# A change to a kernel

A Trainium2 kernel in raw Bass. Each change is traced through the code before it is run; then its result is given, and at the end why.

## The inputs

From the reference program:

~~~python
D_MODEL = 1024
BATCH = 1
SEQ = 256
DEPTH = 1
HEAD_DIM = 64
N_HEADS_FOX = 8
N_HEADS_MOBA = 8
FOX_WIDTH = N_HEADS_FOX * HEAD_DIM
MOBA_WIDTH = N_HEADS_MOBA * HEAD_DIM
MIX_WIDTH = FOX_WIDTH + MOBA_WIDTH
IN_WIDTH = 3 * FOX_WIDTH + 3 * MOBA_WIDTH + N_HEADS_FOX
Q_BLOCK = 128
MOBA_BLOCK = 256
MOBA_TOPK = 3
MOBA_Q_CHUNK = 64
NUM_BUCKETS = 32
MAX_DISTANCE = 128
N_EXPERTS = 32
TOP_K = 4
D_EXPERT = D_MODEL
SWIGLU_LIMIT = 7.0
SWIGLU_ALPHA = 1.702
EXPERT_ROW_BLOCK = 128
RMS_EPS = 1e-6
DEPTH_2 = 2
GRID_W = 64
A_HEADS = 8
A_KV_HEADS = 2
A_GROUPS = A_HEADS // A_KV_HEADS
ROPE_THETA = 10000.0
POOL_WINDOWS = (2, 4, 8, 16)
POOL_GROUP = 128
POOL_WIDTH = POOL_GROUP * len(POOL_WINDOWS)
C_HEADS = 8
NA_ROWS = 8
NA_COLS = 16
A_Q = A_HEADS * HEAD_DIM
A_KV = A_KV_HEADS * HEAD_DIM
C_W = C_HEADS * HEAD_DIM
N_BRANCH = 3
BRANCH_WIDTH = 512
IN_WIDTHS = (A_Q, A_KV, A_KV, POOL_WIDTH, C_W, C_W, C_W, N_BRANCH * D_MODEL)
D_IN = sum(IN_WIDTHS)
D_FF = 2816
CONV_W = 3
def setup_inputs(seed=0):
    out = dict(first_inputs(seed))
    for name, value in second_inputs(seed + 1).items():
        if name != "x":
            out[name + "_2"] = value
    return out
def setup_inputs(seed=0):
    import zlib
    import numpy as np
    out = dict(_drawn_inputs(seed))
    spreads = {}
    factors = {'g_post_ffn': 2.857,
     'b_gate_up': 8.0,
     'b_down': 8.0,
     'qk_norm_q_2': 5.612,
     'qk_norm_k_2': 5.384,
     'conv_b_2': 5.023}
    for name, (base, spread) in spreads.items():
        noise = np.random.default_rng([zlib.crc32(name.encode()), seed]).standard_normal(out[name].shape)
        drawn = base * np.exp(spread * noise) if base else spread * noise
        out[name] = jnp.asarray(drawn.astype(out[name].dtype))
    for name, factor in factors.items():
        out[name] = (out[name] * factor).astype(out[name].dtype)
    return out
~~~

## The kernel

This version passes the check below. Parts that the changes do not touch are left out, as marked.

~~~python
import math
import concourse.bass as bass
import numpy as np
from concourse import mybir
from contextlib import ExitStack
F32 = mybir.dt.float32
F32R = mybir.dt.float32r
I32 = mybir.dt.int32
U32 = mybir.dt.uint32
ALU = mybir.AluOpType
ACT = mybir.ActivationFunctionType
AX_X = mybir.AxisListType.X
P = 128
T = 256
TT = T // P
D = 1024
KC = D // P
UNIT = 2048
HEADS, DH = 8, 64
# ... lines 20 to 26 left out
RING = 6
RING_L = 3
HALVES = 2
MOE_UNITS = 12
STAGED = 6
AHEAD_UNTIL = 28
EXPERTS, TOPK = 32, 4
CAP = 64
# ... lines 35 to 40 left out
GRID_W, GRID_H = 64, T // 64
# ... lines 42 to 46 left out
FT = D_FF // P
# ... lines 48 to 51 left out
COLUMNS = 220
# ... lines 53 to 57 left out
def shape_tables():
    parts = {}
# ... lines 60 to 71 left out
    bands = []
# ... lines 73 to 90 left out
    parts["numbers"] = np.tile(np.arange(T), (P, 1))
    parts["fold"] = np.tile(np.eye(EXPERTS), (P // EXPERTS, 1))
# ... lines 93 to 117 left out
def halves_slots():
# ... lines 119 to 122 left out
    slots, owner, holds = {}, {}, {}
    for l in range(LAYERS):
        for u in SPLIT:
            slot = slot_of(l, u)
# ... lines 127 to 137 stand in the diff
        held_by[u] = of_slot[-1] if of_slot else None
        of_slot.append(u)
        turns[u] = len(of_slot)
    return order, slots, turns, held_by
# ... lines 142 to 144 left out
    def bank(self, name):
        if self.at % 8 == self.held:
            self.at += 1
        b = self.at % 8
        self.at += 1
        self.jobs[name] = [b, self.uses[b], 0]
        self.uses[b] += 1
    def tile(self, name):
        self.bank(name)
        self.tiles += 1
        self.jobs[name][2] = self.tiles
# ... lines 156 to 159 left out
    def attention(self, s, after_scores, after=None):
        for tt in range(TT):
# ... lines 162 to 168 left out
IN1 = [f"{n}{i}" for n in ("qa", "ka", "va", "qb", "kb", "vb") for i in range(2)]
# ... lines 170 to 185 left out
def plan_first():
    p = Plan()
    p.tile("cond")
    def ada_units(r, n):
        if f"ada{r}" not in p.jobs:
            p.bank(f"ada{r}")
        for k in range(n):
            p.unit(f"ada{r}")
# ... lines 194 to 211 stand in the diff
    project(IN1[2:6])
    p.attention("a", lambda: project(IN1[6:]))
    def two_modulations():
        ada_units(1, KC)
        ada_units(2, KC // 2)
        p.held = p.jobs["ada2"][0]
        ada_rows(1)
# ... lines 219 to 233 left out
def plan_layer():
# ... lines 235 to 239 left out
    def project_wide(names):
        for n in names:
            parts = [n + part for part in "ab"]
# ... lines 243 to 293 left out
        self.engine, self.semaphore, self.base, self.n = engine, semaphore, 0, 0
# ... lines 295 to 299 left out
        self.before, self.per_turn = (self.base + self.n if i is not None else 0), per_turn
# ... lines 301 to 304 left out
def build(nc, x_in, c_in, w_ada, b_ada, g_pre_mix, g_post_mix, w_in, b_forget, rel_bias, w_out, g_pre_ffn,
# ... lines 306 to 309 left out
    JF, JL = first.jobs, layer.jobs
    N_UNITS, N_TILES = layer.units, layer.tiles
    with ExitStack() as ctx:
        def sb(name, width, dt=F32, parts=P):
            return ctx.enter_context(nc.sbuf_tensor(name, [parts, width], dt))
        def sem(name):
            return ctx.enter_context(nc.semaphore(name))
# ... lines 317 to 323 left out
        with nc.sbuf_tensor("ring_low", [P, MOE_UNITS * UNIT], F32R) as ring_r:
            pass
        ring = sb("ring", MOE_UNITS * UNIT)
        with nc.sbuf_tensor("hT_hi", [P, KC * T], F32R) as hT_hi_t:
            pass
        hT_t = sb("hT", KC * T)
        hT = hT_t[:, :].rearrange("p (k t) -> p k t", k=KC)
# ... lines 331 to 336 stand in the diff
            pass
        with nc.sbuf_tensor("gated_lo_rest", [P, 12 * T], F32R) as gated_lo_rest_t:
            pass
        mixT_t = sb("mixT", 12 * T)
        mixT = mixT_t[:, :].rearrange("p (c t) -> p c t", c=12)
        with nc.sbuf_tensor("qkv_low", [P, 6 * 1024], F32R) as qkv_r:
            pass
        qkv = sb("qkv", 6 * 1024)
        with nc.sbuf_tensor("consts_low", [P, shape_table.shape[1]], F32R) as consts_r:
            pass
        consts = sb("consts", shape_table.shape[1])
        side = sb("side", 2048)
# ... lines 349 to 352 left out
        def const(name, parts=slice(0, P)):
            a, n = table_at[name]
            return consts[parts, a:a + n]
        def scratch(at, n):
            return ring[:, RING * UNIT + at:RING * UNIT + at + n]
        used = [0]
        def little(n):
            a = used[0]
            used[0] += n
            return small[:, a:a + n]
        def by_tile(a):
            return a.rearrange("p (t e) -> p t e", t=TT)
        ident, ones = const("ident"), const("ones")
        causal, bands = by_tile(const("causal")), const("bands").rearrange("p (s g t) -> p s g t", s=TT, g=4)
        eps, meansq, root, rstd, halves = little(1), little(TT), little(TT), little(TT), little(4)
        top, negtop, total, scale = (little(TT * HEADS) for _ in range(4))
# ... lines 369 to 374 left out
        modrows = [probs_t[:, 2048:2560], qkv[:, 0:512], qkv[:, 512:1024]]
        tables = scratch(4096, 4096).rearrange("p (t h k) -> p t h k", t=TT, h=HEADS)
        turned = scratch(8192, HEADS * (T + P)).rearrange("p (h q) -> p h q", h=HEADS)
        gpre_m, gpost_m, gpre_f, gpost_f = (scratch(1024 * i, 1024) for i in range(4))
        gate_m, gain_f, shift_f, gate_f = gpost_m, gpre_f, gpre_m, mixT_t[:, 2048:3072]
        hT1_hi, mix_lo = (gated_lo_rest_t[:, 0:KC * T].rearrange("p (k t) -> p k t", k=KC) for _ in range(2))
        bands_from, bands_n = table_at["bands"]
        hT1_lo = consts_r[:, bands_from:bands_from + bands_n].rearrange("p (k t) -> p k t", k=KC)
# ... lines 383 to 395 stand in the diff
        with nc.sbuf_tensor("pick_low", [P, KC * EXPERTS], F32R) as pick_r:
            pass
        wrt = sb("wrt", KC * EXPERTS)[:, :].rearrange("p (k e) -> p k e", k=KC)
        brt, logits = little(EXPERTS), by_tile(little(TT * EXPERTS))
        best, bestf, gate4 = (by_tile(little(TT * n)) for n in (8, 8, TOPK))
        gsum = little(TT)
        gates_te, chosen, place = (by_tile(little(TT * EXPERTS)) for _ in range(3))
        nblk, ends, starts = (little(1)[0:EXPERTS, :] for _ in range(3))
        blkpos = by_tile(little(TT * (BLOCKS + 1)))
# ... lines 405 to 443 left out
        slots = numbers[:, 0:CAP]
# ... lines 445 to 464 left out
        def gated_lo(c, n=None):
            part, at_ = (low_1, c) if c < FT - 12 else (low_2, c - (FT - 12))
# ... lines 467 to 478 left out
        columns, next_columns = sb("columns", COLUMNS), sb("next_columns", COLUMNS)
# ... lines 480 to 487 left out
        neighbours = nc.dram_tensor("neighbours", (LAYERS, P, TT, HEADS, T), F32, kind="Internal").ap()
        banks = [ctx.enter_context(nc.psum_tensor(f"bank{b}", [P, 512], F32)) for b in range(8)]
        consts_in, bada_in, gpre_in, small_in, x_in_sem = sem("consts_in"), sem("bada_in"), sem("gpre_in"), sem("small_in"), sem("x_in")
        columns_in, forget_in = sem("columns_in"), sem("forget_in")
# ... lines 492 to 498 stand in the diff
        bands_in, pick_ready = sem("bands_in"), sem("pick_ready")
        landed_l = [sem(f"landed_l{s}") for s in range(RING_L)]
        high_done, low_done, hT_high = (sem(n) for n in ("high_done", "low_done", "hT_high"))
        unit_done, tile_done = sem("unit_done"), sem("tile_done")
        unit_done_l, tile_done_l = sem("unit_done_l"), sem("tile_done_l")
        bank_free = [sem(f"bank_free{b}") for b in range(8)]
        bank_free_l = [sem(f"bank_free_l{b}") for b in range(8)]
        dve_own, act_own, pool_own = sem("dve_own"), sem("act_own"), sem("pool_own")
        negmax_ready, exp_done, prob_ready = (sem(n) for n in ("negmax_ready", "exp_done", "prob_ready"))
        squares, means, roots = sem("squares"), sem("means"), sem("roots")
        h_ready, fox_ready, scan_in, log_in = sem("h_ready"), sem("fox_ready"), sem("scan_in"), sem("log_in")
        table_out, rpb_out, table_in, x_mid = sem("table_out"), sem("rpb_out"), sem("table_in"), sem("x_mid")
        gates_in, gates_exp, route_ready = sem("gates_in"), sem("gates_exp"), sem("route_ready")
        bias_in = sem("bias_in")
        moe_used = [sem(f"moe_used{s}") for s in range(MOE_UNITS)]
        sel_ready, gathered, xrow_ready, xg_turned, xg_ready = (sem(n) for n in ("sel_ready", "gathered", "xrow_ready", "xg_turned", "xg_ready"))
        begins_ready, in_slot_ready, slots_filled, slots_ready, sums_clear = (
            sem(n) for n in ("begins_ready", "in_slot_ready", "slots_filled", "slots_ready", "sums_clear"))
        bias_high, bias_ready, y_high = sem("bias_high"), sem("bias_ready"), sem("y_high")
        clamped, sig_ready, act_ready, act_turned, actT_ready = (sem(n) for n in ("clamped", "sig_ready", "act_ready", "act_turned", "actT_ready"))
        y_ready, moe_done, tile_rows = sem("y_ready"), sem("moe_done"), sem("tile_rows")
        layer_in, params_in, gpost_in = sem("layer_in"), sem("params_in"), sem("gpost_in")
        bias_l_in, bias_masked = sem("bias_l_in"), sem("bias_masked")
        mixed_high, mixed_low, summed, low_copied, gated = (
            sem(n) for n in ("mixed_high", "mixed_low", "summed", "low_copied", "gated"))
        merged_sum, merged_high, hT_chunk = sem("merged_sum"), sem("merged_high"), sem("hT_chunk")
        qk_means, rope_ready, branch_ready, gated_ready = sem("qk_means"), sem("rope_ready"), sem("branch_ready"), sem("gated_ready")
        conv_in, conv_ready, gelu_ready = sem("conv_in"), sem("conv_ready"), sem("gelu_ready")
        out_done, cond_in, bdown_in, neighbours_out = (sem(n) for n in ("out_done", "cond_in", "bdown_in", "neighbours_out"))
# ... lines 528 to 543 left out
        def emptied(name):
            return bank_free[JF[name][0]], JF[name][1] + 1
        def emptied_l(name, l):
            b, use, _ = JL[name]
# ... lines 548 to 554 left out
        def unit_at(slot):
            return ring[:, slot * UNIT:(slot + 1) * UNIT]
# ... lines 557 to 559 left out
            return low_done, l * len(SPLIT) + (SPLIT.index(u) + 1)
        def split_halves(u, l):
            return halves_of[half_slot[l, u]]
        def first_landed(u):
# ... lines 564 to 574 stand in the diff
        def _(sp):
            w_in_v = w_in[0].rearrange("(k p) n -> p k n", p=P)
            w_out_v = w_out[0].rearrange("(k p) n -> p k n", p=P)
            sources = [w_ada[0, P * k:P * k + P, 0:UNIT] for k in range(KC)]
            sources += [w_in_v[:, :, 256 * u:256 * u + 256] for u in range(len(IN1))]
            sources += [w_ada[0, P * k:P * k + P, UNIT:2 * UNIT] for k in range(KC)]
            ada2 = [w_ada[0, P * k:P * k + P, 2 * UNIT:3 * UNIT] for k in range(KC)]
            out_sources = [w_out_v[:, 2 * u:2 * u + 2, :] for u in range(OUT_UNITS)]
            sources += ada2[:KC // 2] + out_sources[:2] + ada2[KC // 2:] + out_sources[2:]
            for u in first_order:
# ... lines 585 to 587 left out
                if first_held[u] is not None:
                    sp.wait_ge(unit_done, first_held[u] + 1)
                elif u == 26:
                    sp.wait_ge(unit_done, KC + len(IN1))
# ... lines 592 to 597 left out
                sp.dma_start(shape, source).then_inc(landed[first_slot[u]], 16)
# ... lines 599 to 602 left out
            def load_unit(e, u):
                if u < KC:
                    sp.dma_start(unit_at(u), hidden_rows(e)[:, u, :]).then_inc(landed_moe[u], 16)
                else:
                    wdn = w_down[0, bass.ds(e, 1)].rearrange("e (v p c) n -> (e p) v (c n)", p=P, c=2)
                    sp.dma_start(unit_at(u), wdn[:, u - KC, :]).then_inc(landed_moe[u], 16)
# ... lines 609 to 617 left out
                    load_staged(e, u)
            sp.wait_ge(*full("bturn7"))
            for u in (0, 1):
                load_staged(1, u)
# ... lines 622 to 637 stand in the diff
            for u in (6, 7):
                load_unit(0, u)
            sp.wait_ge(*full("logits4"))
            load_staged(1, 2)
            sp.wait_ge(*emptied("list"))
# ... lines 643 to 685 left out
        def _(pe):
            seen = Seen()
# ... lines 688 to 695 left out
            def take(name):
                b, use, _ = (JF if state["l"] is None else JL)[name]
                bank_emptied(b, use)
                return banks[b]
            def read(*names):
                jobs, last = JF if state["l"] is None else JL, {}
                for n in names:
                    b, use, _ = jobs[n]
                    last[b] = max(use + 1, last.get(b, 0))
                for b, times in last.items():
                    bank_emptied(b, times)
            def tile(last):
                last.then_inc(tile_done if state["l"] is None else tile_done_l, 1)
            def next_unit():
                u = state["unit"]
                state["unit"] += 1
                if state["l"] is None:
                    pe.wait_ge(*first_landed(u))
# ... lines 714 to 716 left out
            def used(last):
                last.then_inc(unit_done if state["l"] is None else unit_done_l, 1)
            def turn_tile(prefix, tt, shifted=()):
                if shifted:
                    read(*shifted)
                else:
                    pe.wait_ge(h_ready, seen(h_ready))
                for g in range(2):
                    b = take(f"{prefix}{2 * tt + g}")
                    for kk in range(4):
                        c = (4 * g + kk) * P
                        last = pe.transpose(b[:, kk * P:kk * P + P], htok[:, tt, c:c + P], ident)
                    tile(last)
            def next_halves(k):
                state["unit"] += 1
                return unit_halves(k, state["unit"] - 1)
            def unit_halves(k, u):
                if state["l"] is None:
                    pe.wait_ge(low_first, SPLIT_1.index(u) + 1)
                else:
                    pe.wait_ge(*low_half_done(u, state["l"]))
                return [a.rearrange("p (k n) -> p k n", k=k)
# ... lines 739 to 747 stand in the diff
                for i in range(2):
                    for k in range(KC):
                        last = split_product(b[:, i * T:i * T + T], [a[:, k, i * P:i * P + P] for a in w_halves],
                                             [a[:, k, :] for a in hT_halves()], k == 0, k == KC - 1)
                used(last)
            def split_project(name):
                b, w_halves = take(name), next_halves(KC)
# ... lines 755 to 757 left out
            def split_project_tile(b, w_halves, tt, groups=()):
                for k in range(KC):
                    if groups and k % 4 < 3:
                        pe.wait_ge(hT_chunk, seen(hT_chunk))
# ... lines 762 to 766 left out
            def wide_project_T(name):
                w_high, w_low = next_halves(KC)
                for i, part in enumerate("ab"):
                    b = take(name + part)
                    rows = slice(i * P, i * P + P)
                    for k in range(KC):
                        pe.matmul(b[:, :].rearrange("p (h t) -> p h t", h=2), w_high[:, k, rows], hT_both[:, :, k, :],
                                  start=(k == 0), stop=False, skip_group_check=True)
                        last = pe.matmul(b[:, T:2 * T], w_low[:, k, rows], hT_hi[:, k, :], start=False, stop=(k == KC - 1),
                                         skip_group_check=True)
# ... lines 777 to 789 left out
            def split_rows_by_tile(bs, rows, units, await_rows, chunks):
                w_halves = {}
# ... lines 792 to 806 left out
            def split_rows_product(name, rows, chunks, await_rows, by_tile=0):
                bs = [take(f"{name}{j}") for j in range(4)]
                for u in range(chunks // 2):
# ... lines 810 to 813 left out
                    w_halves = next_halves(2)
# ... lines 815 to 839 left out
            def values(s, value):
                for tt in range(TT):
                    pe.wait_ge(prob_ready, seen(prob_ready))
# ... lines 843 to 854 left out
                for p in range(PAIRS):
# ... lines 856 to 858 left out
                    for c in range(TT):
                        for h in pair:
                            o = DH * (h % 2)
                            if causal_only:
                                last = pe.matmul(b[o:o + DH, c * P:T], value(h, c), turned[:, h, c * T:c * T + T - c * P],
                                                 start=(c == 0), stop=(c == TT - 1), skip_group_check=True)
                            else:
                                last = pe.matmul(b[o:o + DH, 0:T], value(h, c), turned_l[:, h, c, :], start=(c == 0),
                                                 stop=(c == TT - 1))
# ... lines 868 to 874 stand in the diff
                    take(f"ada{r}")
                    for j in range(4):
                        pe.matmul(b[32 * j:32 * j + 32, :], pick12[:, 4 * r + j, :], bada, start=True, stop=False)
                for k in ks:
                    weights = first_unit(next_unit())
                    for j in range(4):
                        last = pe.matmul(b[32 * j:32 * j + 32, :], condrep[:, k, :],
                                         weights[:, 512 * j:512 * j + 512], start=False, stop=(k == KC - 1))
                    used(last)
            def ada_rows(r):
                read(f"ada{r}")
# ... lines 886 to 914 stand in the diff
                    last = pe.matmul(b[o:o + DH, 0:T], wfdup[:, k, :], hT[:, k, :], start=(k == 0), stop=(k == KC - 1))
            tile(last)
            project_set(IN1[2:6])
            read(*IN1[0:6])
# ... lines 919 to 1092 left out
            for l in range(LAYERS):
# ... lines 1094 to 1136 left out
                for u in range(6):
                    bs, w_halves = [take(f"branch{u}{i}") for i in range(2)], next_halves(4)
# ... lines 1139 to 1166 left out
        def _(dve):
            own, seen = Chain(dve, dve_own), Seen()
            state = dict(l=None)
            def await_full(name):
                dve.wait_ge(*(full(name) if state["l"] is None else full_l(name, state["l"])))
            def await_own(name):
                dve.wait_ge(*(emptied(name) if state["l"] is None else emptied_l(name, state["l"])))
            def leave(last, name):
                job, free = (JF, bank_free) if state["l"] is None else (JL, bank_free_l)
                last.then_inc(free[job[name][0]], 1)
            def bank(name):
                return banks[(JF if state["l"] is None else JL)[name][0]]
# ... lines 1179 to 1191 left out
            def normalise(between=lambda: None):
                for tt in range(TT):
# ... lines 1194 to 1197 left out
                    dve.tensor_tensor(probs[:, tt, :, 0:n], probs[:, tt, :, 0:n],
                                      scale[:, r].unsqueeze(2).broadcast_to([P, HEADS, n]), ALU.mult).then_inc(prob_ready, 1)
                    if tt == 0:
                        between()
            def row_scale():
                dve.wait_ge(roots, seen(roots))
                own(dve.reciprocal(rstd, root))
# ... lines 1205 to 1207 left out
            def weighted(tt, sources, gate, done):
                for half in range(2):
                    columns_ = slice(512 * half, 512 * half + 512)
                    dve.wait_ge(squares, seen(squares))
                    if half == 1:
                        dve.tensor_tensor(meansq[:, tt:tt + 1], halves[:, 2 * tt:2 * tt + 1],
                                          halves[:, 2 * tt + 1:2 * tt + 2], ALU.add).then_inc(means, 1)
                    done(dve.tensor_tensor(htok[:, tt, columns_], sources[half], gate[:, columns_], ALU.mult), half)
            def tile_rstd(tt):
                dve.wait_ge(roots, seen(roots))
                own(dve.reciprocal(rstd[:, tt:tt + 1], root[:, tt:tt + 1]))
            def layer_rows(prefix, tt, gate):
                if tt == 0:
                    dve.wait_ge(tile_rows, seen(tile_rows))
                else:
                    await_full(f"{prefix}3")
                names = [f"{prefix}{2 * tt + half}" for half in range(2)]
                weighted(tt, [bank(n)[:, :] for n in names], gate, lambda last, half: leave(last, names[half]))
            def layer_scaled(prefix, tt, signal):
                tile_rstd(tt)
                await_own(f"{prefix}{2 * tt + 1}")
                scaled(tt).then_inc(signal, 1)
            dve.memset(eps, EPS)
            dve.memset(zeros, 0.0)
            dve.memset(wfdup, 0.0)
# ... lines 1233 to 1240 stand in the diff
                ada_rows(r, 0, takes)
            def ada_rows(r, first_row, takes):
                for j, what in enumerate(takes, first_row):
                    n, half = f"mod{4 * r + j}", slice(512 * (j % 2), 512 * (j % 2) + 512)
                    await_full(n)
                    leave(what(bank(n)[:, :], half), n)
            def shift(to):
                return lambda row, half: dve.tensor_copy(to[:, half], row)
            def gain(to, g):
                return lambda row, half: dve.scalar_tensor_tensor(out=to[:, half], in0=row, scalar=1.0,
                                                                  in1=g[:, half], op0=ALU.add, op1=ALU.mult)
            def gate(to, g):
# ... lines 1253 to 1300 stand in the diff
                last = dve.tensor_copy(wfdup[:, :, group], wf)
            last.then_inc(forget_in, 1)
            first_low(2, 3)
            await_full("forget")
            leave(dve.tensor_scalar(fz, bank("forget")[0:FOX_ROWS, 0:T], bforget[0:FOX_ROWS, :], None, ALU.add),
                  "forget")
            await_own("forget")
            dve.scalar_tensor_tensor(out=fa, in0=fz, scalar=-1.0, in1=fz, op0=ALU.mult, op1=ALU.max)\
# ... lines 1309 to 1527 left out
            for l in range(LAYERS):
# ... lines 1529 to 1624 left out
                for u in range(BRANCH_UNITS):
                    for i in range(2):
                        n, c = f"branch{u}{i}", 4 * (u % 2) + 2 * i
                        await_full(n)
                        part = gates[u // 2][:, c:c + 2, :]
# ... lines 1630 to 1669 left out
        def _(act):
            own, seen = Chain(act, act_own), Seen()
            state = dict(l=None)
            def await_full(name):
                act.wait_ge(*(full(name) if state["l"] is None else full_l(name, state["l"])))
            def bank(name):
                return banks[(JF if state["l"] is None else JL)[name][0]]
            def leave(last, name):
                job, free = (JF, bank_free) if state["l"] is None else (JL, bank_free_l)
                last.then_inc(free[job[name][0]], 1)
# ... lines 1680 to 1700 left out
            def take_root():
                act.activation(root, meansq, ACT.Sqrt, bias=eps).then_inc(roots, 1)
# ... lines 1703 to 1708 left out
            def tile_root(tt):
                act.activation(root[:, tt:tt + 1], meansq[:, tt:tt + 1], ACT.Sqrt, bias=eps).then_inc(roots, 1)
            def squares_of(tt, sources):
                to = htok[:, tt, :] if state["l"] is None else squared[tt][0]
# ... lines 1713 to 1715 left out
            def layer_squares(prefix, tt):
                if tt == 0:
                    act.wait_ge(tile_rows, seen(tile_rows))
                else:
                    await_full(f"{prefix}3")
                squares_of(tt, [bank(f"{prefix}{2 * tt + half}")[:, :] for half in range(2)])
            def post_root(tt):
                act.wait_ge(means, seen(means))
                tile_root(tt)
            def pre_root(tt, signal):
                act.wait_ge(signal, seen(signal))
                to = qkv[:, 2048 + 1024 * tt:3072 + 1024 * tt] if state["l"] is None else squared[tt][1]
# ... lines 1728 to 1737 stand in the diff
            act.wait_ge(cleared, 1)
            square_x()
            def first_high(*numbers):
                for n in numbers:
                    u = SPLIT_1[n]
                    if HALVES <= n < len(IN1):
                        act.wait_ge(unit_done, SPLIT_1[n - HALVES] + 1)
# ... lines 1745 to 1754 stand in the diff
                    i = int(n[-1])
                    to = views[n[:-1]]
                    if n[0] == "v":
                        copy(n, to[:, :, 256 * i:256 * i + 256])
                    else:
                        copy(n, to[:, 2 * i:2 * i + 2, :], scale=QK_SCALE if n[0] == "q" else 1.0)
            for i in range(2):
                first_high(i + HALVES)
                projections([IN1[i]], proj1)
# ... lines 1764 to 1766 left out
            act.activation(fe, fe, ACT.Ln, bias=ones[0:FOX_ROWS, 0:1]).then_inc(scan_in, 1)
# ... lines 1768 to 1777 left out
            def turn_and_out_high(s, between=()):
# ... lines 1779 to 1781 left out
                for p in range(PAIRS):
                    await_full(f"{s}out{p}")
# ... lines 1784 to 1826 left out
            def rows_high(i):
                act.wait_ge(down_done, i + 1)
                for half in range(2):
                    here = slice(CAP * half, CAP * half + CAP)
                    last = act.activation(y_halves[here, half, :], banks[6][here, :], ACT.Copy,
                                          scale=slot_gate[here, bass.ds(i, 1)])
# ... lines 1833 to 1844 left out
            def turn_high(prefix, tt, column, groups=(0, 1)):
                tokens = slice(P * tt, P * tt + P)
                for g in groups:
                    n = f"{prefix}{2 * tt + g}"
                    await_full(n)
                    for kk in range(4):
                        k = 4 * g + kk
                        last = act.activation(hT_hi[:, k, tokens], bank(n)[:, kk * P:kk * P + P], ACT.Copy,
                                              scale=column[:, k:k + 1])
# ... lines 1854 to 1862 left out
            for l in range(LAYERS):
# ... lines 1864 to 1927 left out
                for i in range(12):
# ... lines 1929 to 1933 left out
                    parts = [gates[f // KC][:, f % KC, :] for f in (2 * i, 2 * i + 1)]
# ... lines 1935 to 1974 left out
                for c in range(UPAIRS):
                    if c >= 2:
                        act.wait_ge(conv_ready, l * (UPAIRS - 1) + (c - 1))
                    for half, name in enumerate(("val", "gate")):
                        n = f"{name}{c}"
                        j = 2 * c + half
                        if j < 3:
                            await_full(n)
                        else:
                            copy_low(n, lambda m: conv[j % 4][:, m, :])
                            take_high(l, FIRST_UP + j + 3)
                            act.wait_ge(summed, seen(summed))
                        for m in range(2):
                            f = FT * half + 2 * c + m
                            last = act.activation(conv[j % 4][:, m, :], up_part(bank, j, m), ACT.Identity, scale=tap(l, 44, f),
                                                  bias=c_bias[:, f:f + 1])
# ... lines 1991 to 2000 left out
        def _(pool):
# ... lines 2002 to 2004 left out
            for layer_ in range(LAYERS):
# ... lines 2006 to 2008 left out
                         ((0, 44), 1, conv_rows[88:132, :]), ((44, 88), 1, along(conv_b, layer_)),
                         ((88, 92), 1, along(pool_scale, layer_))]
                assert len(loads) == COLUMNS_IN
                for rows, i, source in loads:
                    pool.dma_start(params[slice(*rows), layer_, i, :], source).then_inc(columns_in, 16)
            pool.wait_ge(cleared, 1)
            pool.wait_ge(unit_done, KC - 2)
            early = sum(table_at[n][1] for n in ("ident", "ones", "picks"))
            w_f = w_in[0].rearrange("(k p) n -> p k n", p=P)[:, :, 6 * MIX:6 * MIX + HEADS]
            masks, rest = slice(early, bands_from), slice(bands_from + bands_n, shape_table.shape[1])
            loads = [(consts[:, masks], shape_table[:, masks]), (consts[:, rest], shape_table[:, rest]),
                     (wf, w_f), (rel33[0:BUCKETS, :], rel_bias),
                     *[(bforget[group, :], b_forget[0].rearrange("(h a) -> h a", a=1)) for group in fox_groups]]
# ... lines 2022 to 2030 stand in the diff
            pool.wait_ge(table_out, 16)
            pool.dma_start(distances.rearrange("q h d -> q (h d)"),
                           distance_rows.rearrange("h d -> (h d)").partition_broadcast(P)).then_inc(table_out, 16)
# ... lines 2034 to 2043 left out
            for to, source in loads:
                pool.dma_start(to, source).then_inc(vectors_in, 16)
# ... lines 2046 to 2050 left out
            for layer_ in range(LAYERS):
                for r in range(GRID_H):
                    for rk in range(GRID_H):
                        start = layer_ * GRID_W * pitch + (rk - r + NA_ROWS - 1) * RPB_ROW + NA_COLS - 1
                        source = bass.AP(rpb_copies.tensor, start, [[pitch - 1, GRID_W], [RPB_HEAD, HEADS], [1, GRID_W]])
                        to = neighbours[layer_, GRID_W * (r % 2):GRID_W * (r % 2) + GRID_W, r // 2, :,
                                        GRID_W * rk:GRID_W * rk + GRID_W]
                        pool.dma_start(to, source).then_inc(neighbours_out, 16)
            pool.wait_ge(h_ready, 3)
# ... lines 2060 to 2063 left out
            pool.tensor_tensor(bias_halves[1], brows, bias_halves[0].bitcast(F32), ALU.subtract).then_inc(bias_ready, 1)
            def pick_rows(rows):
                pool.tensor_copy(pick_r[:, 0:4 * CAP].rearrange("p (r s) -> p r s", r=4),
                                 ident[:, rows].unsqueeze(2).broadcast_to([P, 4, CAP])).then_inc(pick_ready, 1)
# ... lines 2068 to 2088 left out
            for l in range(LAYERS):
# ... lines 2090 to 2111 left out
                for c in range(UPAIRS):
                    pool.wait_ge(gelu_ready, l * UPAIRS + (c + 1))
                    value, gate = conv[2 * (c % 2)], conv[2 * (c % 2) + 1]
                    high = gated_hi[:, 2 * c:2 * c + 2, :]
# ... lines 2116 to 2137 left out
~~~

## The check

Each version is built for the chip and then run in the instruction-level simulator with its race detector on. The run must end, and the outputs must be finite and agree with the reference within bounds. A version can fail by a data race, a semaphore race, a deadlock, NaN or inf, wrong values, a read of memory that it has not written, or a refusal by the build. The simulator fills memory that was never written with NaN and refuses most reads of bytes that still belong to an earlier tile. The race detector takes semaphore waits and drains, with what follows from them, as order. Queue order serves between TensorE's matmuls and transposes, except in the row-tile case below; on another engine it does not order a compute instruction's write after an earlier compute instruction's read, whatever the distance. It also counts as data races, when nothing orders them, two engines on one PSUM bank and 32-partition quadrant, reads included; two matmuls from different row tiles of one tiling mode into one bank and quadrant; and two Pool instructions in which different Q7 cores both read or both write the same 16 partitions, the cores being counted from each operand's start partition. A wait on an engine's compute instruction covers its earlier compute instructions. Most reads of SBUF or PSUM bytes last written under another tensor's name are refused, padding included.

## Change 1, to the kernel above

~~~diff
--- before.py
+++ after.py
@@ -127,11 +127,13 @@
             owner[l, u], slots[l, u], holds[slot] = holds.get(slot), slot, (l, u)
     return slots, owner
 def first_slots():
-    at_bands, at_qkv, at_side, at_htok = range(RING, RING + 4)
+    at_bands, at_qkv, at_side, at_htok, at_tables, at_tables_2, at_probs, at_values = range(RING, RING + 8)
     order = [*range(FIRST_OUT_1 + 2), *OUT_1[2:], *range(FIRST_OUT_1 + 2, LAST_OUT_1)]
-    slots = {u: u % RING for u in range(26)}
-    slots.update({26: at_bands, 27: at_qkv, 28: at_side, 29: at_htok, 30: 2, 31: 3, 32: 4, 33: 5, 38: 0, 39: 1,
-                  34: 2, 35: 3, 36: at_bands, 37: at_side})
+    slots = {u: u for u in range(RING)}
+    slots.update({6: at_tables, 7: at_tables_2, 8: at_probs, 9: at_values})
+    slots.update({u: (u - 10) % RING for u in range(10, 26)})
+    slots.update({26: at_bands, 27: at_qkv, 28: at_side, 29: at_htok, 30: 4, 31: 5, 32: 0, 33: 1, 38: 2, 39: 3,
+                  34: 4, 35: 5, 36: at_bands, 37: at_side})
     turns, held_by, holds = {}, {}, {}
     for u in order:
         of_slot = holds.setdefault(slots[u], [])
@@ -194,18 +196,17 @@
     def ada_rows(r):
         for j in row_order(r):
             p.tile(f"mod{4 * r + j}")
-    def ada(r):
-        ada_units(r, KC)
-        ada_rows(r)
     def project(names):
         for n in names:
             p.bank(n)
             p.unit(n)
-    ada(0)
+    ada_units(0, KC - 2)
     for l in range(LAYERS):
         p.tile(f"columns{l}")
     for j in range(4):
         p.tile(f"h{j}")
+    ada_units(0, 2)
+    p.tile("modcols")
     project(IN1[:2])
     p.tile("table")
     p.tile("forget")
@@ -331,6 +332,8 @@
         x = sb("x", TT * D)[:, :].rearrange("p (t d) -> p t d", t=TT)
         htok_t = sb("htok", TT * D)
         htok = htok_t[:, :].rearrange("p (t d) -> p t d", t=TT)
+        with nc.sbuf_tensor("probs_low", [P, TT * HEADS * T], F32R) as probs_r:
+            pass
         probs_t = sb("probs", TT * HEADS * T)
         probs = probs_t[:, :].rearrange("p (t h k) -> p t h k", t=TT, h=HEADS)
         with nc.sbuf_tensor("out_halves", [P, 1024 + T], F32R) as out_r:
@@ -383,13 +386,14 @@
         mix_hi = hT_hi_t[:, :].rearrange("p (k t) -> p k t", k=KC)
         fox_rhs = side[0:FOX_ROWS, :].rearrange("p (h k) -> p h k", h=HEADS)
         bada, trow = mixT_t[64:76, 2560:3072], mixT_t[96:96 + HEADS, 2048:2560]
-        crow = mixT_t[96:96 + KC, 2560:2560 + P]
+        crow, gprow = (mixT_t[96:96 + KC, 2560 + P * i:2560 + P * i + P] for i in range(2))
         pick12 = const("picks", slice(64, 76))[:, 0:12 * 32].rearrange("p (c m) -> p c m", c=12)
         buckets = const("picks", slice(0, BUCKETS + 1))
         condrep = little(KC * 32).rearrange("p (k m) -> p k m", k=KC)
         wf = little(KC * HEADS).rearrange("p (k n) -> p k n", k=KC)
         wfdup = probs_t[:, 3584:3584 + KC * DH].rearrange("p (k n) -> p k n", k=KC)
         bforget, rel33 = little(1), little(HEADS)
+        gpre_cols, shift_cols, gain_cols = (little(KC) for _ in range(3))
         fcum = little(T)[0:FOX_ROWS, :]
         fz, fa, fe, fm = (probs_t[0:FOX_ROWS, 2560 + T * i:2560 + T * i + T] for i in range(4))
         fox_groups = [slice(a, a + HEADS) for a in range(0, FOX_ROWS, 32)]
@@ -492,7 +496,8 @@
         fox_in, vectors_in = sem("fox_in"), sem("vectors_in")
         cleared, cond_rows = sem("cleared"), sem("cond_rows")
         high_first, low_first, out_high, hT_whole = (sem(n) for n in ("high_first", "low_first", "out_high", "hT_whole"))
-        landed = [sem(f"landed{s}") for s in range(RING + 4)]
+        h1_chunk = sem("h1_chunk")
+        landed = [sem(f"landed{s}") for s in range(RING + 8)]
         first_order, first_slot, first_turn, first_held = first_slots()
         landed_moe = [sem(f"landed_moe{s}") for s in range(MOE_UNITS)]
         landed_staged = [sem(f"landed_staged{s}") for s in range(STAGED)]
@@ -564,11 +569,19 @@
             return landed[first_slot[u]], 16 * first_turn[u]
         def first_unit(u):
             s = first_slot[u]
-            return unit_at(s) if s < RING else (const("bands"), qkv[:, 0:UNIT], side[:, :], htok_t[:, :])[s - RING]
+            if s < RING:
+                return unit_at(s)
+            return (const("bands"), qkv[:, 0:UNIT], side[:, :], htok_t[:, :], unit_at(8), unit_at(9), probs_t[:, 0:UNIT],
+                    qkv[:, 4096:4096 + UNIT])[s - RING]
         def first_halves(u):
             n = SPLIT_1.index(u)
             high = MOE_UNITS - HALVES + n % HALVES if n < len(IN1) else MOE_UNITS - OUT_UNITS + n - len(IN1)
-            return [ring_r[:, slot * UNIT:(slot + 1) * UNIT] for slot in (high, first_slot[u])]
+            s = first_slot[u]
+            if s < RING:
+                low = ring_r[:, s * UNIT:(s + 1) * UNIT]
+            else:
+                low = {RING + 6: probs_r[:, 0:UNIT], RING + 7: qkv_r[:, 4096:4096 + UNIT]}[s]
+            return [ring_r[:, high * UNIT:(high + 1) * UNIT], low]
         def rows_unit(slot):
             return unit_at(slot).rearrange("p (k n) -> p k n", k=2)
         @block.sync
@@ -622,16 +635,16 @@
             sp.wait_ge(*full("bout3"))
             load_staged(1, 4)
             sp.wait_ge(unit_done, 33 + 1)
-            for u in (4, 5):
+            for u in (0, 1):
                 load_unit(0, u)
             sp.wait_ge(unit_done, 35 + 1)
-            for u in (2, 3):
+            for u in (4, 5):
                 load_unit(0, u)
             sp.wait_ge(unit_done, 37 + 1)
             for u in (3, 5):
                 load_staged(1, u)
             sp.wait_ge(unit_done, first.units)
-            for u in (0, 1, 8, 9, 10, 11):
+            for u in (2, 3, 8, 9, 10, 11):
                 load_unit(0, u)
             sp.wait_ge(h_ready, 3)
             sp.wait_ge(*emptied("mod11"))
@@ -739,9 +752,10 @@
                         for a in (first_halves(u) if state["l"] is None else split_halves(u, state["l"]))]
             def hT_halves():
                 return (hT1_hi, hT1_lo) if state["l"] is None else (hT_hi, hT_lo)
-            def split_product(out, a, b, start, stop):
+            def split_product(out, a, b, start, stop, interleaved=False):
                 for i, (a_half, b_half) in enumerate(((0, 0), (1, 0), (0, 1))):
-                    last = pe.matmul(out, a[a_half], b[b_half], start=start and i == 0, stop=stop and i == 2)
+                    last = pe.matmul(out, a[a_half], b[b_half], start=start and i == 0, stop=stop and i == 2,
+                                     skip_group_check=interleaved)
                 return last
             def split_project_T(name):
                 b, w_halves = take(name), next_halves(KC)
@@ -868,7 +882,10 @@
                     tile(last)
             pe.wait_ge(consts_in, 16)
             pe.wait_ge(cond_rows, 1)
-            tile(pe.transpose(take("cond")[:, 0:KC], crow, const("ident", slice(96, 96 + KC))[:, 96:96 + KC]))
+            b, ident8 = take("cond"), const("ident", slice(96, 96 + KC))[:, 96:96 + KC]
+            pe.transpose(b[:, 0:KC], crow, ident8)
+            pe.wait_ge(gpre_in, 16)
+            tile(pe.transpose(b[:, KC:2 * KC], gprow, ident8))
             def ada_units(r, ks):
                 b = banks[JF[f"ada{r}"][0]]
                 if ks[0] == 0:
@@ -886,29 +903,49 @@
                 for j in row_order(r):
                     tile(pe.matmul(take(f"mod{4 * r + j}")[:, :], ones[32 * j:32 * j + 1, :],
                                    modrows[r][32 * j:32 * j + 1, :], start=True, stop=True))
-            def ada(r):
-                ada_units(r, range(KC))
-                ada_rows(r)
             read("cond")
             pe.wait_ge(bada_in, 16)
-            ada(0)
+            ada_units(0, range(KC - 2))
             pe.wait_ge(columns_in, 16 * LAYERS * COLUMNS_IN)
             for l in range(LAYERS):
                 b = take(f"columns{l}")
                 pe.transpose(b[:, 0:P], params[:, l, 0, :], ident)
                 tile(pe.transpose(b[:, P:COLUMNS], params[0:COLUMNS - P, l, 1, :], ident[0:COLUMNS - P, 0:COLUMNS - P]))
-            turn_tile("h", 0)
-            turn_tile("h", 1, ("mod0", "mod1"))
-            read(*[f"h{j}" for j in range(4)])
+            pe.wait_ge(h_ready, seen(h_ready))
+            for g in range(4):
+                b = take(f"h{g}")
+                for kk in range(2):
+                    for tt in range(TT):
+                        c = (2 * g + kk) * P
+                        last = pe.transpose(b[:, kk * T + tt * P:kk * T + tt * P + P], htok[:, tt, c:c + P], ident)
+                tile(last)
+            ada_units(0, range(KC - 2, KC))
+            read("ada0")
+            b = take("modcols")
+            for c in range(4):
+                last = pe.matmul(b[:, 4 * c:4 * c + 4], modrows[0][:, P * c:P * c + P], ident[:, 0:P:32], start=True, stop=True)
+            tile(last)
+            def first_project_T(name):
+                b, w_halves = take(name), next_halves(KC)
+                for k in range(KC):
+                    if k % 2 == 0:
+                        pe.wait_ge(h1_chunk, k // 2 + 1)
+                    else:
+                        read(f"h{k // 2}")
+                    for i in range(2):
+                        last = split_product(b[:, i * T:i * T + T], [a[:, k, i * P:i * P + P] for a in w_halves],
+                                             [a[:, k, :] for a in hT_halves()], k == 0, k == KC - 1, True)
+                used(last)
             def project_set(names):
                 for n in names:
                     (split_project if n[0] == "v" else split_project_T)(n)
-            project_set(IN1[0:2])
+            first_project_T(IN1[0])
+            project_set(IN1[1:2])
             pe.wait_ge(small_in, SMALL_IN)
             pe.wait_ge(cleared, 1)
             tile(pe.matmul(take("table")[0:HEADS, :], rel33[0:BUCKETS + 1, :], buckets, start=True, stop=True))
             pe.wait_ge(forget_in, 1)
-            pe.wait_ge(hT_whole, 1)
+            pe.wait_ge(hT_whole, KC)
             b = take("forget")
             for k in range(KC):
                 for o in (0, DH):
@@ -1233,8 +1270,11 @@
             dve.memset(bforget, 0.0)
             dve.memset(rel33[BUCKETS:BUCKETS + 1, :], 1.0).then_inc(cleared, 1)
             await_full("cond")
+            dve.tensor_copy(gpre_cols, bank("cond")[:, KC:2 * KC])
             leave(dve.tensor_copy(condrep, bank("cond")[:, 0:KC].unsqueeze(2).broadcast_to([P, KC, 32])), "cond")
-            dve.wait_ge(gpre_in, 16)
+            for l, to in enumerate((columns, next_columns)):
+                await_full(f"columns{l}")
+                leave(dve.tensor_copy(to[:, :], bank(f"columns{l}")[:, 0:COLUMNS]), f"columns{l}")
             def ada(r, takes):
                 await_full(f"ada{r}")
                 leave(dve.tensor_copy(modrows[r], bank(f"ada{r}")[:, :]), f"ada{r}")
@@ -1253,48 +1293,41 @@
                 return lambda row, half: dve.tensor_tensor(to[:, half], row, g[:, half], ALU.mult)
             row_scale()
             for tt in range(TT):
-                last = dve.scalar_tensor_tensor(out=htok[:, tt, :], in0=x[:, tt, :], scalar=rstd[:, tt:tt + 1], in1=gpre_m,
-                                                op0=ALU.mult, op1=ALU.mult)
-            own(last)
+                last = dve.tensor_scalar(htok[:, tt, :], x[:, tt, :], rstd[:, tt:tt + 1], None, ALU.mult)
+            last.then_inc(h_ready, 1)
             await_full("ada0")
             leave(dve.tensor_copy(modrows[0], bank("ada0")[:, :]), "ada0")
-            for tt in range(TT):
-                parts = [htok[:, tt, 512 * half:512 * half + 512] for half in range(2)]
-                for half, part in enumerate(parts):
-                    await_full(f"mod{2 + half}")
-                    last = dve.scalar_tensor_tensor(out=part, in0=bank(f"mod{2 + half}")[:, :], scalar=1.0, in1=part,
-                                                    op0=ALU.add, op1=ALU.mult)
-                    if tt == 1:
-                        leave(last, f"mod{2 + half}")
-                if tt == 0:
-                    own(last)
-                else:
-                    await_own("mod3")
-                for half, part in enumerate(parts):
-                    await_full(f"mod{half}")
-                    last = dve.tensor_tensor(part, part, bank(f"mod{half}")[:, :], ALU.add)
-                    if tt == 1:
-                        leave(last, f"mod{half}")
-                if tt == 0:
-                    last.then_inc(h_ready, 1)
+            await_full("modcols")
+            by_row = bank("modcols")[:, 0:16].rearrange("p (c j) -> p j c", c=4)
+            dve.tensor_copy(shift_cols.rearrange("p (j c) -> p j c", j=2), by_row[:, 0:2, :])
+            leave(dve.scalar_tensor_tensor(out=gain_cols.rearrange("p (j c) -> p j c", j=2), in0=by_row[:, 2:4, :], scalar=1.0,
+                                           in1=gpre_cols.rearrange("p (j c) -> p j c", j=2), op0=ALU.add, op1=ALU.mult),
+                  "modcols")
+            await_own("modcols")
             def first_low(*numbers):
                 for n in numbers:
                     dve.wait_ge(high_first, n + 1)
                     u = SPLIT_1[n]
                     high, low = first_halves(u)
                     dve.tensor_tensor(low, first_unit(u), high.bitcast(F32), ALU.subtract).then_inc(low_first, 1)
-            for j in range(4):
-                if j == 2:
+            def whole(k):
+                await_full(f"h{k // 2}")
+                dve.tensor_scalar(hT[:, k, :], bank(f"h{k // 2}")[:, k % 2 * T:k % 2 * T + T], gain_cols[:, k:k + 1],
+                                  shift_cols[:, k:k + 1], ALU.mult, ALU.add).then_inc(hT_whole, 1)
+            whole(0)
+            for k in range(KC):
+                if k + 1 < KC:
+                    whole(k + 1)
+                dve.wait_ge(hT_whole, k + 1)
+                dve.wait_ge(hT_high, seen(hT_high))
+                last = dve.tensor_tensor(hT1_lo[:, k, :], hT[:, k, :], hT1_hi[:, k, :].bitcast(F32), ALU.subtract)
+                if k % 2 == 0:
+                    last.then_inc(h1_chunk, 1)
+                else:
+                    leave(last, f"h{k // 2}")
+                if k == 0:
                     first_low(0)
-                dve.wait_ge(hT_high, seen(hT_high))
-                part = (slice(0, P), slice(4 * (j % 2), 4 * (j % 2) + 4), slice(P * (j // 2), P * (j // 2) + P))
-                last = dve.tensor_tensor(hT1_lo[part], bank(f"h{j}")[:, :].rearrange("p (k t) -> p k t", k=4),
-                                         hT1_hi[part].bitcast(F32), ALU.subtract)
-                leave(last, f"h{j}")
             first_low(1)
-            for l, to in enumerate((columns, next_columns)):
-                await_full(f"columns{l}")
-                leave(dve.tensor_copy(to[:, :], bank(f"columns{l}")[:, 0:COLUMNS]), f"columns{l}")
             dve.wait_ge(small_in, SMALL_IN)
             dve.wait_ge(cleared, 1)
             for group in fox_groups[:2]:
@@ -1728,10 +1761,10 @@
                 own(act.activation(to, x[:, tt, :], ACT.Square, scale=D ** -0.5, accum_out=meansq[:, tt:tt + 1]))
                 tile_root(tt)
             act.dma_start(crow, c_in[0].rearrange("(k p) -> k p", p=P)).then_inc(cond_in, 16)
+            act.dma_start(gprow, g_pre_mix[0].rearrange("(k p) -> k p", p=P)).then_inc(gpre_in, 16)
             act.dma_start(bada, b_ada[0].rearrange("(r n) -> r n", n=512)).then_inc(bada_in, 16)
             early = sum(table_at[n][1] for n in ("ident", "ones", "picks"))
             act.dma_start(consts[:, 0:early], shape_table[:, 0:early]).then_inc(consts_in, 16)
-            act.dma_start(gpre_m, g_pre_mix[0].partition_broadcast(P)).then_inc(gpre_in, 16)
             act.wait_ge(cond_in, 16)
             act.activation(crow, crow, ACT.Silu).then_inc(cond_rows, 1)
             act.wait_ge(x_in_sem, 16)
@@ -1745,10 +1778,11 @@
                     act.wait_ge(*first_landed(u))
                     act.activation(first_halves(u)[0], first_unit(u), ACT.Copy).then_inc(high_first, 1)
             first_high(0)
-            for j in range(4):
-                await_full(f"h{j}")
-                act.activation(hT1_hi[:, 4 * (j % 2):4 * (j % 2) + 4, P * (j // 2):P * (j // 2) + P],
-                               bank(f"h{j}")[:, :].rearrange("p (k t) -> p k t", k=4), ACT.Copy).then_inc(hT_high, 1)
+            act.wait_ge(*emptied("modcols"))
+            for k in range(KC):
+                await_full(f"h{k // 2}")
+                act.activation(hT1_hi[:, k, :], bank(f"h{k // 2}")[:, k % 2 * T:k % 2 * T + T], ACT.Identity,
+                               scale=gain_cols[:, k:k + 1], bias=shift_cols[:, k:k + 1]).then_inc(hT_high, 1)
             first_high(1)
             def projections(names, views):
                 for n in names:
@@ -2022,9 +2056,6 @@
             assert 16 * len(loads) == SMALL_IN
             for to, source in loads:
                 pool.dma_start(to, source).then_inc(small_in, 16)
-            for j in range(4):
-                pool.wait_ge(*emptied(f"h{j}"))
-            pool.tensor_tensor(hT, hT1_hi.bitcast(F32), hT1_lo.bitcast(F32), ALU.add).then_inc(hT_whole, 1)
             pool.dma_start(side[0:FOX_ROWS, :], fox_table).then_inc(fox_in, 16)
             pool.wait_ge(*emptied("table"))
             pool.dma_start(distance_rows, trow).then_inc(table_out, 16)
~~~

### Trace

1. The diff, hunk by hunk.
- `first_slots`: slots grow to `RING + 8`. Units 6 and 7 go to `at_tables`, `at_tables_2`; 8 and 9 to `at_probs`, `at_values`; 10 to 25 to `(u - 10) % RING`; the late units rotate.
- `plan_first`: ada0 is split 6 + 2 units, mod0 to mod3 go, and one tile `modcols` comes.
- `probs_low` aliases `probs`; `gprow` and three 8-wide `little` columns are added.
- `h1_chunk` and four more `landed` semaphores.
- `first_unit`, `first_halves`: the new places.
- sync: MoE units load in another order.
- PE: `cond` takes two transposes, h tiles are regrouped by chunk, `modcols` matmuls and `first_project_T` are added, `hT_whole` becomes a count of 8.
- DVE: columns copied early, `htok` only scaled, gain and shift columns formed, new `whole(k)`.
- ACT: `gprow` load; `hT1_hi` from the bank by `ACT.Identity` with scale and bias.
- Pool: the `hT` sum is removed.

2. Slots. Units 0 to 9 now each have a fresh slot, so none waits. Unit 10 takes slot 0 after unit 0 and unit 20 takes slot 4. Units 22, 23, 24, 25 hold 0, 1, 2, 3, so 32, 33, 38, 39 follow them there; 30 and 31 follow 20 and 21 in 4 and 5, then 34 and 35. On sync, after `unit_done, 33 + 1` slots 0 and 1 are reloaded; after 35 + 1, slots 4 and 5; at the end 2 and 3. Each matches its last user. Closed by `34: 4, 35: 5`.

3. New unit places. Unit 8 is `probs_t[:, 0:UNIT]`, below `modrows[0]` at 2048:2560, the f rows at 2560:3584 and `wfdup` at 3584:4096. Its low half is written under `probs_r` and read under `probs_r`. Unit 9 does the same with `qkv` and `qkv_r`. Units 6 and 7 lie in ring slots 8 and 9, where `tables` arrives only after `emptied("table")`, behind unit 9 on PE. The hidden scratch target of `square_x` cannot be judged. No printed line collides.

4. `cond` and gains. `gprow` is `mixT_t[96:104, 2688:2816]`, beside `crow` at 2560:2688, disjoint; PE waits `gpre_in, 16` before reading it. DVE copies `bank("cond")[:, KC:2 * KC]` before the `leave`. For `modcols`, `ident[:, 0:P:32]` picks rows 0, 32, 64, 96, so column `4 * c + j` is row j, chunk c. `by_row` puts k = 4j + c, with j 0,1 the shift and 2,3 the gain, as the old mod0/1 and mod2/3. `gpre_cols` is read by DVE after `await_full("modcols")`, which PE reaches after `read("cond")`, so its write is ordered. Values and order hold here.

5. Banks. The printed plan gives, taking cond as bank 0 with nothing held, ada0 1, columns 2 and 3, h0 to h3 4 to 7, modcols 0, qa0 1, qa1 2, table 3, forget 4. Each has one `leave`; h{g} is left at odd k. Could the early columns wait hang DVE? PE reaches the columns after `ada_units(0, range(KC - 2))`, which needs only `pick12`, `condrep`, `bada` and landed units; DVE has already left `cond`. No cycle there.

6. h banks after modcols. Chunk k stands in bank `h{k // 2}`, columns `k % 2 * T`. Two engines now read it.
DVE: `await_own("modcols")`, then `whole(0)`: `await_full("h0")`, then `dve.tensor_scalar(hT[:, 0, :], bank("h0")[:, 0:T], ...)`.
ACT: `act.wait_ge(*emptied("modcols"))`, `await_full("h0")`, then `act.activation(hT1_hi[:, 0, :], bank("h0")[:, 0:T], ACT.Identity, ...)`.
Is either ordered after the other? ACT's two waits are met by the DVE gain instruction and by PE, both before `whole(0)`. DVE's first `hT_high` wait stands at k = 0 after both `whole(0)` and `whole(1)`. ACT waits on no `hT_whole`. So both engines read bank h0, all four quadrants, with nothing between them, and the same semaphore increment releases both. The Trainium skill's PSUM page states that ScalarE and VectorE reads of one bank and quadrant collide, reads against reads included, and the check counts that as a data race.

7. Do later trips repeat it? At k = 1, DVE `whole(2)` reads h1 after `hT_high` has reached only 1, while ACT may be on chunk 2, also h1. The last trip is `whole(7)` on h3, issued at k = 6 after `hT_high` 6, against ACT chunk 6 or 7 on h3. The pattern holds for each bank. The old code had ACT read bank h{j}, then DVE read it after `hT_high`, and let Pool sum the halves from SBUF; the removed block took the bank order with it.

8. `first_project_T`. Two groups, `b[:, 0:T]` and `b[:, T:2T]`, are interleaved over k in one bank, both with `start` at k = 0. Does the second start harm the first? At k = 0, i = 0 sums three products. Then i = 1 starts, and by the PSUM page's zero region its `first_mm` clears the written-bits of the whole 2 KiB bank on all four quadrants. At k = 1, i = 0 runs without start on clear bits and overwrites, losing chunk 0's product from the first 128 outputs of qa0. `skip_group_check=interleaved` passes the group check but does not alter the bits. `wide_project_T` starts both column halves with one matmul, so it does not meet this. That is a second fault, giving finite wrong values.

9. Remaining places. `h1_chunk` is counted 1 to 4 at even k, and PE waits `k // 2 + 1`; at odd k, `read(h{k // 2})` follows the `leave`. The lo write at k follows `hT_high` k + 1, so both halves are ready for PE. `hT` is read for `forget` after `hT_whole, KC`, met by eight increments. `hT1_lo` uses `consts_r` over the bands, which nothing loads before unit 26, and that waits `unit_done, KC + len(IN1)`. `first_low(0)` needs `high_first` 1, issued by ACT ahead of its chunk loop. No deadlock shows. The width of `small` for 24 further columns is on a left-out line; nothing printed shows it exceeded.

10. Weighing. Two faults stand. The ScalarE and VectorE reads of bank h0 are unordered in every schedule and are met before qa0 is projected. The lost partial sum would show only when outputs are compared. The race detector is on during the run, so the forecast is a data race on the PSUM bank of h0 first, with wrong values behind it.

Verdict before the run: it fails with a data race (chance of passing: 3 in 100).

### Result

The version failed with a data race.

~~~text
PsumBankConflict: PSUM bank conflict (core 0): DVE READ(bank4) and the earlier Activation READ(bank4) both use PSUM bank 4, partitions 0-31, and nothing orders them: the earlier instruction is Activation instruction #10 and engine DVE is only synchronized with Activation instructions through #8.
Prior Instruction I-9621 : ACT Activation wait:S[tile_done]>=4 out=[dt.float32r@gated_lo_rest_set:[[3072, 128], [1, 256]]] in=[dt.float32@bank4_set:[[512, 128], [1, 256]], dt.float32@small_set+676:[[2040, 128], [1, 1]], dt.float32@small_set+684:[[2040, 128], [1, 1]], 0] func=ActivationFunctionType.Identity  update:S[hT_high]++1
Current Instruction I-7686 : DVE TensorScalarPtr wait:S[tile_done]>=4 out=[dt.float32@hT_set:[[2048, 128], [1, 256]]] in=[dt.float32@bank4_set:[[512, 128], [1, 256]], dt.float32@small_set+684:[[2040, 128], [1, 1]], dt.float32@small_set+676:[[2040, 128], [1, 1]]] op0=AluOpType.mult reverse0=False op1=AluOpType.add reverse1=False apply_transpose=False is_tensor_scalar_addr=False is_scalar_tensor_tensor=False is_tensor_tensor_scan=False negate_second_output=False  update:S[hT_whole]++1
~~~

## Trying a fix

Steps 6 and 7 found this: the DVE read of bank4 is `whole(0)` on h0, the earlier Activation read, instruction #10, is chunk 0's `hT1_hi`, and both wait only `tile_done` 4. DVE must wait for both ACT reads of a bank. Step 8's start flag in `first_project_T` needs mending too.

~~~diff
--- before.py
+++ after.py
@@ -935,5 +935,5 @@
                     for i in range(2):
                         last = split_product(b[:, i * T:i * T + T], [a[:, k, i * P:i * P + P] for a in w_halves],
-                                             [a[:, k, :] for a in hT_halves()], k == 0, k == KC - 1, True)
+                                             [a[:, k, :] for a in hT_halves()], k == 0 and i == 0, k == KC - 1, True)
                 used(last)
             def project_set(names):
@@ -1312,4 +1312,5 @@
                     dve.tensor_tensor(low, first_unit(u), high.bitcast(F32), ALU.subtract).then_inc(low_first, 1)
             def whole(k):
+                dve.wait_ge(hT_high, 2 * (k // 2) + 2)
                 await_full(f"h{k // 2}")
                 dve.tensor_scalar(hT[:, k, :], bank(f"h{k // 2}")[:, k % 2 * T:k % 2 * T + T], gain_cols[:, k:k + 1],
~~~

For each h bank ACT now finishes both chunks before DVE reads, and `leave` at odd k still follows both engines. ACT's chunk loop awaits only PE tiles, so no cycle arises; `hT_high` reaches 8 there, the largest count awaited in DVE's chunk loop. In qa0 only the first matmul clears the bits, so column half 1 overwrites at k = 0 and both halves then accumulate. Hidden users of `hT`, `probs` or `qkv` remain the main risk. Chance of passing: 80 in 100.

The patched version passed the check.

The run confirms that, with both mends in, no conflict is left and the values agree; neither hunk was tested alone, and the patched version was not run on a chip. The wait cures the bank fault. It gives up overlap: at odd k up to 5, `whole(k + 1)` awaits ACT's two chunks of the next bank before DVE forms chunk k's `hT1_lo` and leaves its bank.

## Why change 1 failed

The deciding rule is in the stated check and the Trainium skill's PSUM page: two engines on one bank and quadrant conflict, reads included. Before the change, DVE read h{j} only after `hT_high`, and Pool formed `hT` from SBUF.

A chip would be harmed when the reads overlap: that page measured `PSUM_COLLISION` and mostly wrong data for ScalarE read against VectorE read.

The trace in hindsight. Steps 5 to 7 decided it and hold. Step 8's second fault holds too, but no run shows its wrong values: the failing version stopped at the race. Steps 3 and 9 left the target of `square_x` and the width of `small` to left-out lines; the patched version's pass shows no fault from either.

To carry over. When a change lets two engines access one PSUM bank and 32-partition quadrant, check that something orders them, even if both only read. When it interleaves two accumulation groups on disjoint columns of one bank and quadrant, check that no matmul there starts while another group is still open; starting only at the first matmul is one way.
